# One step of a two-layer hybrid SSD, attention and LRU model

A Trainium2 kernel in Tile, and a series of changes to it. Each change is traced through the code, then its result is given.

The kernel keeps the residual stream `X` for 128 prompt and 512 sample tokens in SBUF and runs two layers over it, with mixers, gated convolution feed-forwards and modulation by maps that `Mods` streams in. Weight tiles rotate through `Weights`: a sync-queue DMA fills `wraw`, ScalarE writes the high part `whi`, GpSimd writes the low part `wlo`, and `mm3` accumulates three TensorE products of high and low parts in PSUM. `start()` loads constants, inputs and parameters, transposes the tokens, normalises them and feeds the first `gemm` through the generator `blocks()`. All semaphores come from the recorded accesses of each tile, and a tile's slot is reused only after its last accessor, with `bufs` slots per tag. A small clock with `tick`, `after` and `spawn` decides the order in which the Python code issues background work.

## The inputs

The reference program's inputs, by name, type and shape:

~~~text
x_prompt: float32 [1, 128, 1024]
x_sample: float32 [1, 512, 1024]
c: float32 [1, 1024]
cache_attn_k: float32 [1, 1, 256, 8, 2, 64]
cache_attn_v: float32 [1, 1, 256, 8, 128]
state_ssd_fwd: float32 [1, 1, 16, 64, 64]
state_ssd_bwd: float32 [1, 1, 16, 64, 64]
state_lru_fwd: float32 [1, 1, 1024]
state_lru_bwd: float32 [1, 1, 1024]
c_ctx: float32 [1024]
w_mod: float32 [2, 1024, 6144]
b_mod: float32 [2, 6144]
norm_mix_g: float32 [2, 1024]
norm_ffn_g: float32 [2, 1024]
ssd_attn_w_in: float32 [1, 1024, 5408]
ssd_conv_w: float32 [1, 4, 1280]
ssd_conv_b: float32 [1, 1280]
ssd_a_log: float32 [1, 2, 16]
ssd_dt_bias: float32 [1, 2, 16]
ssd_d: float32 [1, 16]
ssd_norm_g: float32 [1, 1024]
diff_lambda: float32 [1, 4, 64]
diff_norm_g: float32 [1, 128]
ssd_attn_w_out: float32 [1, 2048, 1024]
lru_w_in: float32 [1, 1024, 2048]
lru_conv_w: float32 [1, 4, 1024]
lru_conv_b: float32 [1, 1024]
lru_wa: float32 [1, 2, 16, 64, 64]
lru_ba: float32 [1, 2, 1024]
lru_wx: float32 [1, 2, 16, 64, 64]
lru_bx: float32 [1, 2, 1024]
lru_lambda: float32 [1, 2, 1024]
lru_w_out: float32 [1, 1024, 1024]
ffn_w_up: float32 [2, 1024, 5632]
ffn_conv_w: float32 [2, 3, 5632]
ffn_conv_b: float32 [2, 5632]
ffn_w_down: float32 [2, 2816, 1024]
final_norm_g: float32 [1024]
~~~

## The kernel

This version passes the check below. Parts that the changes do not touch are left out, as marked.

~~~python
import heapq
import math
from contextlib import ExitStack
import concourse.bass as bass
import concourse.tile as tile
from concourse import mybir
from concourse._compat import with_exitstack
F32 = mybir.dt.float32
F32R = mybir.dt.float32r
AF = mybir.ActivationFunctionType
OP = mybir.AluOpType
AX = mybir.AxisListType.X
D = 1024
KD = D // 128
NP = 128
NS = 512
GAP = 2
S0 = NP + GAP
NT = S0 + NS
HALF = 322
OFF = 512 - HALF
EPS = 1e-6
D_FF = 2816
NF = D_FF // 128
HEADS = 8
PAST = 256
SWAP16 = list(range(16, 32)) + list(range(16))
CHUNKS = [(0, NP)] + [(S0 + 128 * i, S0 + 128 * (i + 1)) for i in range(NS // 128)]
STREAMS = ((0, slice(0, NP)), (1, slice(S0, NT)))
HALVES = ((0, HALF), (HALF, NT))
FF_CHUNKS = (5, 5, 4, 4, 4)
LRU = (9, 9, 23, 2, 10, 7, 9, 3)
class Core:
    pass
class Weights:
    def __init__(self, nc, pool, items):
        self.nc, self.pool, self.items = nc, pool, items
        self.loaded = self.parted = self.next = 0
        self.raw, self.parts = {}, {}
        self.n_raw, self.n_part = 3, 3
    def pump(self):
        while self.loaded < len(self.items) and self.loaded < self.parted + self.n_raw:
            ap, kt, w = self.items[self.loaded]
            t = self.pool.tile([128, 8, 128], F32, name="wraw", tag="wraw", bufs=self.n_raw)[:, :kt, :w]
            self.nc.sync.dma_start(t, ap.rearrange("(k p) c -> p k c", p=128))
            self.raw[self.loaded] = t
            self.loaded += 1
    def ahead(self):
        self.pump()
        while self.parted < len(self.items) and self.parted < self.next + self.n_part:
            ap, kt, w = self.items[self.parted]
            raw = self.raw.pop(self.parted)
            hi = self.pool.tile([128, 8, 128], F32R, name="whi", tag="whi", bufs=self.n_part)[:, :kt, :w]
            lo = self.pool.tile([128, 8, 128], F32R, name="wlo", tag="wlo", bufs=self.n_part)[:, :kt, :w]
            self.nc.scalar.copy(hi, raw)
            self.nc.gpsimd.tensor_sub(lo, raw, hi.bitcast(F32))
            self.parts[self.parted] = (hi, lo)
            self.parted += 1
            self.pump()
    def get(self):
        if self.next >= self.parted:
            self.ahead()
        p = self.parts.pop(self.next)
        self.next += 1
        return p
class Mods:
    def __init__(self, nc, pool, todo):
        self.nc, self.pool, self.todo = nc, pool, todo
        self.loaded = self.next = 0
        self.raw = {}
        self.n_first, self.first = 0, None
        self.late = None
    def pump(self):
        while self.loaded < len(self.todo):
            first = self.loaded < self.n_first
            if self.loaded >= (self.next + 16 if first else max(self.next, self.n_first) + 2):
                break
            ap = self.todo[self.loaded][0]
            w = ap.shape[-1]
            pool, n = (self.first, 16) if first else (self.pool, 2)
            t = pool.tile([128, w], F32, name="mraw", tag="mraw", bufs=n)
            self.nc.sync.dma_start(t, ap)
            self.raw[self.loaded] = t
            self.loaded += 1
    def flush(self):
        if self.late:
            f, self.late = self.late, None
            f()
    def step(self):
        self.flush()
        if self.next < len(self.todo):
            self.todo[self.next][1](self.raw.pop(self.next))
            self.next += 1
            self.pump()
@with_exitstack
def tile_hybrid_step(ctx: ExitStack, tc: tile.TileContext, a, o):
# ... lines 97 to 100 left out
    PSUM = bass.MemoryType.PSUM
    const = ctx.enter_context(tc.tile_pool(name="const", bufs=1))
    keep = ctx.enter_context(tc.tile_pool(name="keep", bufs=1))
    wpool = ctx.enter_context(tc.tile_pool(name="weights", bufs=1))
    dpool = ctx.enter_context(tc.tile_pool(name="scratch", bufs=1, space=bass.MemoryType.DRAM))
    ident = const.tile([128, 128], F32, name="ident")
    tri = const.tile([128, 2, 128], F32, name="tri")
    ones = const.tile([128, 128], F32, name="ones")
    zeros = const.tile([128, 32], F32, name="zeros")
    expo = const.tile([128, 8], F32, name="expo")
    X = keep.tile([128, KD, NT], F32, name="X")
    hhi = [keep.tile([128, NT], F32R, name=f"hhi{i}") for i in range(KD)]
    hlo = [keep.tile([128, NT], F32R, name=f"hlo{i}") for i in range(KD)]
    k.sq = keep.tile([128, NT], F32, name="sq")
    PAR = []
    def rows(name, ap, n):
        PAR.append((name, ap, n))
    def vec(ap):
        return ap.rearrange("(r c) -> r c", c=128)
    rows("b_mod0", vec(a["b_mod"][0]), 48)
    rows("g_mix0", vec(a["norm_mix_g"][0]), 8)
    rows("g_ffn0", vec(a["norm_ffn_g"][0]), 8)
    rows("ssd_cw", a["ssd_conv_w"][0].rearrange("k (t c) -> (k t) c", c=128), 40)
    rows("ssd_cb", vec(a["ssd_conv_b"][0]), 10)
    rows("ssd_g", vec(a["ssd_norm_g"][0]), 8)
    rows("diff_g", vec(a["diff_norm_g"][0]), 1)
    rows("ffn_cw0", a["ffn_conv_w"][0].rearrange("k (t c) -> (k t) c", c=128), 132)
    rows("ffn_cb0", vec(a["ffn_conv_b"][0]), 44)
    rows("b_mod1", vec(a["b_mod"][1]), 48)
    rows("g_mix1", vec(a["norm_mix_g"][1]), 8)
    rows("g_ffn1", vec(a["norm_ffn_g"][1]), 8)
    rows("lru_cw", a["lru_conv_w"][0].rearrange("k (t c) -> (k t) c", c=128), 32)
    rows("lru_cb", vec(a["lru_conv_b"][0]), 8)
    rows("lru_ba", a["lru_ba"][0].rearrange("d (t c) -> (d t) c", c=128), 16)
    rows("lru_bx", a["lru_bx"][0].rearrange("d (t c) -> (d t) c", c=128), 16)
# ... lines 136 to 138 left out
    rows("ffn_cw1", a["ffn_conv_w"][1].rearrange("k (t c) -> (k t) c", c=128), 132)
    rows("ffn_cb1", vec(a["ffn_conv_b"][1]), 44)
    rows("g_fin", vec(a["final_norm_g"]), 8)
    total = sum(n for _, _, n in PAR)
    nblk = (total + 127) // 128
    PC = const.tile([128, nblk * 128], F32, name="PC")
    pcol = {}
    def par(name, i=0, n=1):
        return PC[:, pcol[name] + i:pcol[name] + i + n]
    nc.vector.memset(ones, 1.0)
    nc.vector.memset(zeros, 0.0)
    nc.gpsimd.memset(expo, -0.5)
    nc.vector.memset(X[:, :, NP:S0], 0.0)
    for t in hhi + hlo:
        nc.scalar.copy(t[:, NP:S0], zeros[:, :GAP])
    modc = [const.tile([128, 2, 48], F32, name=f"modc{l}") for l in range(2)]
    acol = [[const.tile([128, 2, KD], F32, name=f"acol{l}{w}") for w in range(2)] for l in range(2)]
    scp = const.tile([128, KD, 32], F32, name="scp")
    acc_pool = ctx.enter_context(tc.tile_pool(name="acc", bufs=1))
    def fma(out, in0, scalar, in1, op0=OP.mult, op1=OP.add, **kw):
        nc.vector.scalar_tensor_tensor(out, in0, scalar, in1, op0=op0, op1=op1, **kw)
    def make_mod(l, part, kt, half=None):
        j0, nj = (0, 4) if half is None else (2 * half, 2)
        np_ = 32 * nj
        def run(raw):
            if half is None:
                m = small()
            elif kt == 0:
# ... lines 167 to 169 left out
            for j in range(nj):
                nc.tensor.matmul(m[32 * j:32 * j + 32, :256], scp[:, kt, :], raw[:, j * 256:(j + 1) * 256],
                                 start=half is None or kt == 0, stop=half is None or kt == KD - 1)
            if half is not None and kt < KD - 1:
                return
            if half is not None or kt == 0:
                k.macc = acc_pool.tile([128, 256], F32, name="macc", tag="macc", bufs=2)
                nc.vector.tensor_copy(k.macc[:np_], m[:np_, :256])
            else:
                nc.vector.tensor_add(k.macc, k.macc, m[:, :256])
            if kt == KD - 1:
                M.late = lambda acc=k.macc: finish(acc)
        def finish(acc):
            t2 = small()
            for t in range(2):
                nc.tensor.transpose(t2[:, np_ * t:np_ * t + np_], acc[:np_, 128 * t:128 * t + 128], ident[:np_, :np_])
            tv = t2[:, :2 * np_].rearrange("p (t j r) -> p j t r", t=2, j=nj)
            i0, n = 8 * part + 2 * j0, 2 * nj
# ... lines 188 to 191 left out
            if part in (1, 4):
                g = par(("g_mix" if part == 1 else "g_ffn") + str(l), 2 * j0, n)
                for s in range(2):
                    fma(acol[l][part // 4][:, s, 2 * j0:2 * j0 + n], modc[l][:, s, i0:i0 + n], 1.0, g,
                        op0=OP.add, op1=OP.mult)
        return run
    items = []
    def add_w(ap, r0, kt, c0, w=128):
        items.append((ap[r0:r0 + 128 * kt, c0:c0 + w], kt, w))
    def map_rows(l, part, kt, c0, w):
        return a["w_mod"][l, kt * 128:(kt + 1) * 128, part * 1024 + c0:part * 1024 + c0 + w]
    todo = [(map_rows(0, part, kt, 512 * half, 512), make_mod(0, part, kt, half))
            for half in range(2) for part in (1, 0) for kt in range(KD)]
    n_first = len(todo)
    todo += [(map_rows(l, part, kt, 0, 1024), make_mod(l, part, kt))
             for l in range(2) for part in range(6) if l or part > 1 for kt in range(KD)]
    mctx = ExitStack()
    M = Mods(nc, mctx.enter_context(tc.tile_pool(name="maps", bufs=1, side="right")), todo)
# ... lines 210 to 225 left out
    def early(c):
        return FF_CHUNKS[c] - 1 if 0 < c < len(FF_CHUNKS) - 1 else FF_CHUNKS[c]
# ... lines 228 to 234 left out
        def ups(c, j0, j1):
            for j in range(starts[c] + j0, starts[c] + j1):
                add_w(up, 0, 8, 128 * j)
                add_w(up, 0, 8, D_FF + 128 * j)
        def downs(c):
            for n in range(8):
                add_w(dn, 128 * starts[c], FF_CHUNKS[c], 128 * n)
# ... lines 242 to 256 left out
    W = Weights(nc, wpool, items)
    k.bg, k.events, k.clock, k.count = [], [], 0, 0
    def after(n, f):
        heapq.heappush(k.events, (k.clock + n, k.count, f))
        k.count += 1
    def tick(n=1):
        k.clock += n
        while k.events and k.events[0][0] <= k.clock:
            heapq.heappop(k.events)[2]()
        for e in list(k.bg):
            e[1] -= n
            while e[1] <= 0:
                try:
                    e[1] += next(e[0])
                except StopIteration:
                    k.bg.remove(e)
                    break
    def spawn(gen):
        e = [gen, 0]
        k.bg.append(e)
        return e
    def until(cond):
        while not cond():
            assert k.bg or k.events
            tick(1)
    def drain(*es):
        until(lambda: not any(e in k.bg for e in es))
    def mm3(ps, w, x, c0, c1, p0, start, stop):
        (whi, wlo), (xhi, xlo) = w, x
        nc.tensor.matmul(ps[:whi.shape[-1], p0:p0 + c1 - c0], whi, xhi[:, c0:c1], start=start, stop=False)
        nc.tensor.matmul(ps[:whi.shape[-1], p0:p0 + c1 - c0], whi, xlo[:, c0:c1], start=False, stop=False)
        nc.tensor.matmul(ps[:whi.shape[-1], p0:p0 + c1 - c0], wlo, xhi[:, c0:c1], start=False, stop=stop)
    def wk(w, kt):
        return w[0][:, kt], w[1][:, kt]
    def wide():
        return k.psum.tile([128, 1024], F32, name="wide", tag=k.wide_tag, bufs=k.wide_bufs)
    def gemm(xs, n=1, n_k=None):
        n_k = n_k or len(xs)
        W.ahead()
        ws, ps = [], []
        for _ in range(n):
            ws.append(W.get())
            ps.append(wide())
        for kt, x in enumerate(xs):
            for w, p in zip(ws, ps):
                for c0, c1 in HALVES:
                    mm3(p, wk(w, kt), x, c0, c1, OFF + c0, kt == 0, kt == n_k - 1)
                tick(2)
        M.step()
        W.ahead()
        return [p[:, OFF:OFF + NT] for p in ps]
    H = list(zip(hhi, hlo))
    def split_into(pair, src, n0=0, n1=NT, lo_eng=None):
        hi, lo = pair
        nc.scalar.copy(hi[:, n0:n1], src)
        (lo_eng or nc.vector).tensor_sub(lo[:, n0:n1], src, hi[:, n0:n1].bitcast(F32))
    def conv(pool, ps, cw, cb, ntaps, t, nt, tag, bufs):
        out = pool.tile([128, NT], F32, name=tag, tag=tag, bufs=bufs)
        conv_into(out, ps, cw, cb, ntaps, t, nt)
        return out
    def conv_into(out, ps, cw, cb, ntaps, t, nt):
        left = ntaps // 2
        nc.scalar.activation(out, ps, AF.Identity, scale=par(cw, left * nt + t), bias=par(cb, t))
        for j in range(ntaps):
            s = j - left
            if s < 0:
                fma(out[:, -s:], ps[:, :NT + s], par(cw, j * nt + t), out[:, -s:])
            elif s > 0:
                fma(out[:, :NT - s], ps[:, s:], par(cw, j * nt + t), out[:, :NT - s])
    def square_acc(src, first):
        if first:
            nc.scalar.activation(k.sq, src, AF.Square)
        else:
            t = k.tmp.tile([128, NT], F32, name="sqt", tag=k.sq_tag, bufs=k.n_sqt)
            nc.scalar.activation(t, src, AF.Square)
            nc.vector.tensor_add(k.sq, k.sq, t)
    def mtile(tag=None):
        if tag is None:
            tag = k.m_tags.pop(0)
            k.m_tags.append(tag)
        return k.psum.tile([128, 512], F32, name="mt", tag=tag, bufs=1)
    def small():
        return mtile("m" if k.narrow else None)
    def rstd_cols():
        m = mtile()
        for c, (c0, c1) in enumerate(CHUNKS):
            nc.tensor.matmul(m[:, 16 * c:16 * c + 16], k.sq[:, c0:c1], ones[:, :16], start=True, stop=True)
        v = acc_pool.tile([128, 5], F32, name="msq", tag="msq", bufs=2)
        nc.vector.tensor_scalar(v, m[:, 0:80:16], 1.0 / D, EPS, op0=OP.mult, op1=OP.add)
        r = acc_pool.tile([128, 5], F32, name="rstd", tag="rstd", bufs=2)
        nc.gpsimd.tensor_tensor(r, v, expo[:, :5], op=OP.pow)
        return r
    def rstd_rows():
        r = rstd_cols()
        if k.wide_tag == "s":
            w = wide()
            rs, rp = w[:, 512:], w[:, :512]
        else:
            rs, rp = mtile(), mtile()
        for c in range(5):
            out = rp[:, :128] if c == 0 else rs[:, 128 * (c - 1):128 * c]
            nc.tensor.matmul(out, r[:, c:c + 1].to_broadcast([128, 128]), ident, start=True, stop=True)
        return rp[:, :128], rs
    def normed(src, A, B):
        rr = rstd_rows()
        ts = {}
        def low(kt):
            t = ts.pop(kt)
            if kt % 2 or not B:
                (nc.gpsimd if kt % 2 else nc.vector).tensor_sub(hlo[kt], t, hhi[kt].bitcast(F32))
                return
            for s, cols in STREAMS:
                fma(hlo[kt][:, cols], t[:, cols], B(s, kt), hhi[kt][:, cols].bitcast(F32), op0=OP.add, op1=OP.subtract)
        for kt in range(KD):
            t = ts[kt] = k.tmp.tile([128, NT], F32, name="sqt", tag=k.sq_tag, bufs=k.n_sqt)
            if kt % 2 or not B:
                nc.gpsimd.memset(t[:, NP:S0], 0.0)
            for s, cols in STREAMS:
                fma(t[:, cols], rr[s], A(s, kt), src[:, kt, cols], op0=OP.mult, op1=OP.mult)
                if B and kt % 2:
                    nc.scalar.activation(t[:, cols], t[:, cols], AF.Identity, bias=B(s, kt))
                elif B:
# ... lines 379 to 381 left out
            if kt:
                low(kt - 1)
        low(KD - 1)
    def modulated(l, which):
        normed(X, lambda s, kt: acol[l][which][:, s, kt:kt + 1],
               lambda s, kt: modc[l][:, s, 24 * which + kt:24 * which + kt + 1])
    def add_gated(ps, n, l, part):
        for s, cols in STREAMS:
            fma(X[:, n, cols], ps[:, cols], modc[l][:, s, 8 * part + n:8 * part + n + 1], X[:, n, cols])
    k.n_sqt, k.sq_tag = 3, "sqt"
    def psum_plan(pool, narrow):
        k.psum = pool
        k.m_tags = ["m", "o"]
        k.narrow = narrow
        k.wide_tag, k.wide_bufs = ("s", 2) if narrow else ("g", 3)
    sctx = ExitStack()
    def small_loads():
        pool = sctx.enter_context(tc.tile_pool(name="state", bufs=1, side="right"))
        dtb = pool.tile([128, 32], F32, name="dtb")
        nega = pool.tile([128, 32], F32, name="nega")
        dcol = pool.tile([128, 8], F32, name="dcol")
        def bcast(ap, n):
            return bass.AP(tensor=ap.tensor, offset=ap.offset, ap=[[0, 128], [1, n]])
        nc.gpsimd.dma_start(dtb, bcast(a["ssd_dt_bias"], 32))
        nc.gpsimd.dma_start(nega, bcast(a["ssd_a_log"], 32))
        for s in range(2):
            d = a["ssd_d"]
            nc.gpsimd.dma_start(dcol[64 * s:64 * s + 64],
                                bass.AP(tensor=d.tensor, offset=d.offset + s, ap=[[0, 64], [2, 8]]))
        ends = []
        for d, nm in enumerate(("state_ssd_fwd", "state_ssd_bwd")):
            t = pool.tile([128, 4, 2, 64], F32, name=f"ends{d}")
            for g in range(2):
                nc.gpsimd.dma_start(t[:, :, g], a[nm][0, 0, 8 * g:8 * g + 8].rearrange("(j h) p n -> (h p) j n", j=4))
            ends.append(t)
        return dtb, nega, dcol, ends
    xd = dpool.tile([128, KD, NT], F32, name="xd")
    def start():
        with ExitStack() as st:
            pool = st.enter_context(tc.tile_pool(name="p0", bufs=1))
            M.first = pool
            crow = pool.tile([16, 128], F32, name="crow")
            nc.sync.dma_start(ident, a["k_const"][:, 0:128])
            nc.sync.dma_start(crow[0:8], vec(a["c"][0]))
            nc.sync.dma_start(crow[8:16], vec(a["c_ctx"]))
            xt = pool.tile([128, 5, D], F32, name="xt")
            for c in range(5):
                nc.sync.dma_start(xt[:, c], a["x_sample"][0, 128 * c - 128:128 * c] if c else a["x_prompt"][0])
            prow = [pool.tile([128, 128], F32, name=f"prow{i}") for i in range(nblk)]
            if total % 128:
                nc.gpsimd.memset(prow[-1], 0.0)
            at = 0
            loads = []
            for name, ap, n in PAR:
                pcol[name] = at
                i = 0
                while i < n:
                    b, r = divmod(at + i, 128)
                    m = min(n - i, 128 - r)
                    loads.append((b, prow[b][r:r + m], ap[i:i + m]))
                    i += m
                at += n
            def param_loads(eng, blocks):
                for b, dst, ap in loads:
                    if b in blocks:
                        eng.dma_start(dst, ap)
            def params(b):
                m = k.psum.tile([128, 512], F32, name="pp", tag="g", bufs=2)
                nc.tensor.transpose(m[:, :128], prow[b], ident)
                nc.vector.tensor_copy(PC[:, 128 * b:128 * b + 128], m[:, :128])
            M.pump()
            param_loads(nc.scalar, (0,))
            W.pump()
            m = mtile("m")
            nc.tensor.transpose(m[:, :16], crow, ident[:16, :16])
            th = pool.tile([128, 16], F32, name="th")
            nc.scalar.activation(th, m[:, :16], AF.Tanh, scale=0.5)
            s2 = pool.tile([128, 16], F32, name="s2")
            fma(s2, th, 1.0, m[:, :16], op0=OP.add, op1=OP.mult)
            nc.vector.memset(scp, 0.0)
            nc.vector.tensor_scalar(scp[:, :, 0:2], s2.rearrange("p (s k) -> p k s", s=2), 0.5, None, op0=OP.mult)
            xn = pool.tile([128, KD, NT], F32, name="xn")
            sums = pool.tile([128, 5], F32, name="sums")
            rs = pool.tile([128, 5], F32, name="rs")
            def unit_rows(c):
                c0, c1 = CHUNKS[c]
                m = k.psum.tile([128, 512], F32, name="rr", tag="g", bufs=2)
                nc.tensor.matmul(m[:, :128], rs[:, c:c + 1].to_broadcast([128, 128]), ident, start=True, stop=True)
                nc.vector.tensor_mul(xn[:, :, c0:c1], X[:, :, c0:c1], m[:, None, :128].to_broadcast([128, KD, 128]))
            for c, (c0, c1) in enumerate(CHUNKS):
                junk = pool.tile([128, D], F32, name="junk", tag="junk", bufs=1)
                if c % 2:
                    fma(junk, xt[:, c], 1.0, xt[:, c], op0=OP.mult, op1=OP.mult, accum_out=sums[:, c:c + 1])
                else:
                    nc.scalar.activation(junk, xt[:, c], AF.Square, accum_out=sums[:, c:c + 1])
                nc.vector.tensor_scalar(rs[:, c:c + 1], sums[:, c:c + 1], 1.0 / D, EPS, op0=OP.mult, op1=OP.add)
                nc.gpsimd.tensor_tensor(rs[:, c:c + 1], rs[:, c:c + 1], expo[:, :1], op=OP.pow)
                g = wide()
                for kt in range(KD):
                    nc.tensor.transpose(g[:, 128 * kt:128 * kt + 128], xt[:, c, 128 * kt:128 * kt + 128], ident)
                nc.scalar.copy(X[:, :, c0:c1], g.rearrange("p (k t) -> p k t", k=KD))
                if c:
                    unit_rows(c - 1)
                if c == 2:
                    params(0)
                for _ in range(3 * (c > 0)):
                    M.step()
            unit_rows(4)
            def scaled(kt):
                t = pool.tile([128, NT], F32, name="xs", tag="xs", bufs=2)
                nc.gpsimd.memset(t[:, NP:S0], 0.0)
                for s, cols in STREAMS:
                    A, B = acol[0][0][:, s, kt:kt + 1], modc[0][:, s, kt:kt + 1]
                    nc.scalar.activation(hhi[kt][:, cols], xn[:, kt, cols], AF.Identity, scale=A, bias=B)
                    nc.vector.tensor_scalar(t[:, cols], xn[:, kt, cols], A, B, op0=OP.mult, op1=OP.add)
                (nc.gpsimd if kt % 2 else nc.vector).tensor_sub(hlo[kt], t, hhi[kt].bitcast(F32))
            def blocks():
                for half in range(2):
                    while M.next < 16 + 16 * half:
                        M.step()
                    M.flush()
                    for kt in range(4 * half, 4 * half + 4):
                        scaled(kt)
                    if half == 0:
                        param_loads(nc.sync, range(1, nblk))
                        nc.gpsimd.dma_start(tri, a["k_const"][:, 128:384].rearrange("p (a b) -> p a b", a=2))
                        k.given = small_loads()
                    else:
                        nc.scalar.dma_start(xd, X)
                        for b in range(1, nblk):
                            params(b)
                    for kt in range(4 * half, 4 * half + 4):
                        yield H[kt]
            return gemm(blocks(), 2, KD)
    def softplus(pool, out, x, sign, n):
        t = pool.tile([128, 4, n], F32, name="sp", tag="xw", bufs=1)
        ax, e, z, p = [t[:, i] for i in range(4)]
        nc.scalar.activation(ax, x, AF.Abs)
        nc.scalar.activation(e, ax, AF.Exp, scale=-1.0)
        nc.vector.tensor_scalar(ax, e, 2.0, None, op0=OP.add)
        nc.vector.reciprocal(z, ax)
        nc.vector.tensor_mul(z, z, e)
        nc.vector.tensor_mul(ax, z, z)
        nc.vector.tensor_scalar(p, ax, 1.0 / 15, None, op0=OP.mult)
        for c in (13, 11, 9, 7, 5, 3):
            fma(p, p, 1.0 / c, ax, op0=OP.add, op1=OP.mult)
        fma(p, p, 1.0, z, op0=OP.add, op1=OP.mult)
        nc.vector.tensor_scalar(e, x, float(sign), 0.0, op0=OP.mult, op1=OP.max)
        fma(out, p, 2.0, e, op0=OP.mult, op1=OP.add)
    def half_unit(xs, evac):
        W.ahead()
        w = W.get()
        for c0, c1 in HALVES:
            ps = k.psum.tile([128, 512], F32, name="gh", tag="g", bufs=2)
            for kt, x in enumerate(xs):
                mm3(ps, wk(w, kt), x, c0, c1, 0, kt == 0, kt == len(xs) - 1)
                tick(1)
            evac(ps[:, :c1 - c0], c0, c1)
        M.step()
        W.ahead()
    lam_init = 0.8 - 0.6 * math.exp(0.0)
    def to_tokens(T, src, t):
        g = wide()
        for c, (c0, c1) in enumerate(CHUNKS):
            nc.tensor.transpose(g[:, 128 * c:128 * c + 128], src[:, c0:c1], ident)
        nc.scalar.copy(T[:, :, 128 * t:128 * t + 128], g[:, :640].rearrange("p (c f) -> p c f", c=5))
    def ssd(ctx2, ps):
        pool = k.tmp = ctx2.enter_context(tc.tile_pool(name="ssd", bufs=1))
        order = [0, 4, 1, 5, 2, 6, 3, 7]
        dtb, nega, dcol, ends = k.given
        nc.scalar.activation(nega, nega, AF.Exp)
        nc.vector.tensor_scalar(nega, nega, -1.0, None, op0=OP.mult)
        BT = conv(pool, ps[0], "ssd_cw", "ssd_cb", 4, 8, 10, "E", 4)
        CT = conv(pool, ps[1], "ssd_cw", "ssd_cb", 4, 9, 10, "CT", 1)
        nc.scalar.activation(BT, BT, AF.Silu)
        nc.scalar.activation(CT, CT, AF.Silu)
        dtT = pool.tile([32, NT], F32, name="dtT", tag="dtT")
        def dt_out(p, c0, c1):
            nc.scalar.copy(dtT[:, c0:c1], p[:32])
        half_unit(H, dt_out)
        dt = pool.tile([128, 160], F32, name="dt")
        acs = pool.tile([128, 160], F32, name="acs")
        wst = pool.tile([128, 160], F32, name="wst")
        cd = pool.tile([128, 5, 2, 8], F32, name="cd")
        Btok = pool.tile([128, 5, 128], F32, name="Btok")
        CBm = pool.tile([128, 5, 2, 2, 128], F32, name="CBm")
        acsT = pool.tile([32, 640], F32, name="acsT", tag="dtT")
        ad = dpool.tile([32, 640], F32, name="ad")
        xtk, zt, Ms, Cs = {}, {}, {}, {}
        k.y_done = 0
        def col(v, c, d, t, h):
            i = 32 * c + 16 * d + 2 * t + h
            return v[:, i:i + 1]
        def prep():
# ... lines 576 to 578 left out
            x = pool.tile([128, 160], F32, name="dA")
# ... lines 580 to 621 left out
        def heads(t, d, n, part, c0, nt):
            src = ad[16 * d + 2 * t:16 * d + 2 * t + 2, c0:]
            nc.sync.dma_start(part, bass.AP(tensor=src.tensor, offset=src.offset, ap=[[0, n], [640, 2], [1, nt]]))
        def mask_terms():
# ... lines 626 to 628 left out
            def load(t):
                es = []
                for d in range(2):
                    e = pool.tile([128, 2, 640], F32, name="E", tag="E", bufs=4)
                    heads(t, d, 128, e, 0, 640)
                    es.append(e)
                pend[t] = es
            load(order[0])
            for i, t in enumerate(order):
# ... lines 638 to 656 left out
                if i % 2 == 0:
# ... lines 658 to 660 left out
                    for d in range(2):
                        q = pool.tile([128, 2, 512], F32, name="Cs", tag="Cs", bufs=2)
# ... lines 663 to 670 left out
                mm = Ms[t] = pool.tile([128, 2, 640], F32, name="M", tag="M", bufs=2)
                nc.gpsimd.tensor_add(mm, es[0], es[1])
                yield 3
        def y_terms():
            for i in range(4):
# ... lines 676 to 678 left out
                S = [[None] * 5, [None] * 5]
                ms = []
                for d in range(2):
                    xw = pool.tile([128, 2, 5, 2, 64], F32, name="xw", tag="xw", bufs=1)
# ... lines 683 to 694 left out
                    fin = pool.tile([128, 128], F32, name="fin", tag="fin", bufs=2)
# ... lines 696 to 700 left out
                    s = S[d][cs[1]] = pool.tile([128, 128], F32, name="S", tag="S", bufs=12)
                    nc.vector.tensor_copy(s, m2[:, :128])
                    nc.scalar.copy(ends[d][:, i], m2[:, 128:256].rearrange("p (g n) -> p g n", g=2))
                    for n in range(1, 4):
                        c, c2 = cs[n], (cs[n] + 1 if d == 0 else cs[n] - 1)
                        s = S[d][c2] = pool.tile([128, 128], F32, name="S", tag="S", bufs=12)
# ... lines 707 to 744 left out
        def tokens(t):
            g = wide()
            for c, (c0, c1) in enumerate(CHUNKS):
                nc.tensor.transpose(g[:, 128 * c:128 * c + 128], X[:, t, c0:c1], ident)
            x = pool.tile([128, 5, 128], F32, name="xtk", tag="xtk", bufs=4)
            nc.scalar.copy(x, g[:, :640].rearrange("p (c f) -> p c f", c=5))
            xtk[t] = x
        for what, t in plan:
# ... lines 753 to 758 left out
            else:
                until(lambda: k.z_done >= n_z - 1)
                z = pool.tile([128, NT], F32, name="zt", tag="zt", bufs=2)
                def z_out(p, c0, c1):
                    nc.scalar.activation(z[:, c0:c1], p, AF.Silu)
# ... lines 764 to 777 left out
    def attention(ctx2, OT):
        pool = k.tmp = ctx2.enter_context(tc.tile_pool(name="att", bufs=1))
        k.n_sqt = 2
        k.m_tags = ["m"]
        rope = pool.tile([128, 2, NS], F32, name="rope")
        nc.sync.dma_start(rope, a["k_rope"].rearrange("p (a t) -> p a t", a=2))
        lp = pool.tile([128, 4, 64], F32, name="lp")
        d = a["diff_lambda"]
        nc.gpsimd.dma_start(lp, bass.AP(tensor=d.tensor, offset=d.offset, ap=[[0, 128], [64, 4], [1, 64]]))
        lv = pool.tile([128, 2], F32, name="lv")
        ls = pool.tile([128, 64], F32, name="ls")
# ... lines 789 to 791 left out
        nlam = pool.tile([128, 1], F32, name="nlam")
        nc.vector.tensor_sub(nlam, lv[:, 1:2], lv[:, 0:1])
        nc.vector.tensor_scalar(nlam, nlam, -lam_init, None, op0=OP.add)
        subg = pool.tile([128, 1], F32, name="subg")
        nc.vector.tensor_scalar(subg, par("diff_g"), 1.0 - lam_init, None, op0=OP.mult)
        def rope_split(f, nm):
            sw = pool.tile([128, NS], F32, name="sw", tag="sw", bufs=2)
            nc.vector.stream_shuffle(sw, f, SWAP16)
            nc.gpsimd.tensor_mul(sw, sw, rope[:, 1])
            nc.vector.tensor_mul(f, f, rope[:, 0])
            nc.vector.tensor_add(f, f, sw)
            hi = pool.tile([128, NS], F32R, name=nm + "hi", tag=nm + "hi", bufs=2)
            lo = pool.tile([128, NS], F32R, name=nm + "lo", tag=nm + "lo", bufs=2)
            split_into((hi, lo), f, 0, NS)
            return hi, lo
        def project(h):
            st = Core()
            pk = pool.tile([128, 2, 128], F32, name="pk", tag="pk", bufs=2)
            st.pv = pool.tile([128, 2, 128], F32, name="pv", tag="pv", bufs=2)
            nc.gpsimd.dma_start(pk, a["cache_attn_k"][0, 0, :, h].rearrange("(i p) c d -> p i (c d)", p=128))
            nc.gpsimd.dma_start(st.pv, a["cache_attn_v"][0, 0, :, h].rearrange("(i p) e -> p i e", p=128))
            for nm in "qk":
                f = pool.tile([128, NS], F32, name="f", tag="f", bufs=2)
                fp = pool.tile([128, NP], F32, name="fp" + nm, tag="fp" + nm, bufs=2)
                def out(p, c0, c1):
                    if c0 == 0:
                        nc.scalar.copy(fp, p[:, :NP])
                        nc.scalar.copy(f[:, :c1 - S0], p[:, S0:c1])
                    else:
                        nc.scalar.copy(f[:, c0 - S0:], p)
# ... lines 822 to 824 left out
                if nm == "k":
# ... lines 826 to 829 left out
                    hi = pool.tile([128, PAST], F32R, name="pkhi", tag="pkhi", bufs=2)
                    lo = pool.tile([128, PAST], F32R, name="pklo", tag="pklo", bufs=2)
                    split_into((hi, lo), m[:, :PAST], 0, PAST)
                    nk = pool.tile([128, 128], F32, name="nk", tag="nk", bufs=2)
# ... lines 834 to 836 left out
            f = pool.tile([128, NT], F32, name="vf", tag=k.sq_tag, bufs=k.n_sqt)
            def outv(p, c0, c1):
                nc.scalar.copy(f[:, c0:c1], p)
            half_unit(H, outv)
            st.v = pool.tile([128, 5, 128], F32, name="v", tag="v", bufs=2)
# ... lines 842 to 850 left out
        def softmax_part(s, p, mx, sm):
            nc.vector.reduce_max(mx, s, axis=AX)
            nc.vector.tensor_scalar(mx, mx, -0.125, None, op0=OP.mult)
            nc.scalar.activation(p, s, AF.Exp, bias=mx, scale=0.125, accum_out=sm)
        def soften(p, sm, n):
            r = pool.tile([128, 2], F32, name="rs", tag="rs", bufs=2)
            nc.vector.reciprocal(r, sm)
            nc.vector.tensor_mul(r[:, 1:2], r[:, 1:2], nlam)
            nc.vector.tensor_scalar(p[0][:, :n], p[0][:, :n], r[:, 0:1], None, op0=OP.mult)
            fma(p[0][:, :n], p[1][:, :n], r[:, 1:2], p[0][:, :n])
        def stats():
            return [pool.tile([128, 2], F32, name=n, tag=n, bufs=2) for n in ("mx", "sm")]
        def scores(u, c):
# ... lines 864 to 879 left out
            p = pool.tile([128, NS + PAST], F32, name="p", tag="p", bufs=4)
# ... lines 881 to 884 left out
        def flip(u):
# ... lines 886 to 889 left out
            pt = pool.tile([128, 6, 128], F32, name="pt", tag="pt", bufs=2)
# ... lines 891 to 895 left out
        def values(u):
            st, j, pt = sts[u[0]], u[1], u[5]
            if j in (0, 4):
                st.o = k.psum.tile([128, 512], F32, name="oo", tag="o", bufs=1)
            if j == 4:
                nc.tensor.matmul(st.o[:, :128], pt[:, 0], st.v[:, 0], start=True, stop=True)
                return
            for i in range(6):
                v = st.v[:, 1 + i] if i < 4 else st.pv[:, i - 4]
                nc.tensor.matmul(st.o[:, 128 * j:128 * j + 128], pt[:, i], v, start=i == 0, stop=i == 5)
        def normalize(src, n):
            w = 128 * n
            sq = pool.tile([128, 512], F32, name="osq", tag="sw", bufs=2)
            v = pool.tile([128, 4], F32, name="ov", tag="ov", bufs=2)
            on = pool.tile([128, 512], F32, name="on", tag="on", bufs=1)
# ... lines 911 to 917 left out
            return on
        def place(on, n, dst):
            m = mtile()
            for j in range(n):
                nc.tensor.transpose(m[:, 128 * j:128 * j + 128], on[:, 128 * j:128 * j + 128], ident)
            nc.scalar.activation(dst, m[:, :128 * n], AF.Copy, scale=subg)
# ... lines 924 to 957 left out
        def residual(n, last):
            def out(p, c0, c1):
                for s, cols in STREAMS:
                    b0, b1 = max(c0, cols.start), min(c1, cols.stop)
                    if b0 < b1:
                        fma(X[:, n, b0:b1], p[:, b0 - c0:b1 - c0], modc[0][:, s, 16 + n:17 + n], X[:, n, b0:b1])
            half_unit(H, out)
            if last:
                square_acc(X[:, n], n == 0)
# ... lines 967 to 975 left out
    with ExitStack() as ev:
        psum_plan(ev.enter_context(tc.tile_pool(name="ps1", bufs=1, space=PSUM)), True)
# ... lines 978 to 980 left out
        evp = ev.enter_context(tc.tile_pool(name="ev", bufs=1))
        OT = evp.tile([128, KD, NT], F32, name="OT")
        with ExitStack() as c2:
            attention(c2, OT)
    def ffn(l, final=None):
        with ExitStack() as st:
            psum_plan(st.enter_context(tc.tile_pool(name=f"psf{l}", bufs=1, space=PSUM)), False)
            pool = k.tmp = st.enter_context(tc.tile_pool(name=f"ffn{l}", bufs=1))
            modulated(l, 1)
            hid, vals = {}, {}
            def up_out(j, gate, ps):
# ... lines 992 to 997 left out
                hi = pool.tile([128, NT], F32R, name="hidh", tag="hidh", bufs=9)
                lo = pool.tile([128, NT], F32R, name="hidl", tag="hidl", bufs=9)
# ... lines 1000 to 1003 left out
            def up(n):
                js = [ups.pop(0) for _ in range(n)]
                for (j, g), ps in zip(js, gemm(H, n)):
                    up_out(j, g, ps)
            def down(c, last):
                xs = [hid.pop(j) for j in range(ffn_starts[c], ffn_starts[c] + FF_CHUNKS[c])]
                for n in range(8):
                    ps = gemm(xs, 1)[0]
                    for s, cols in STREAMS:
                        fma(X[:, n, cols], ps[:, cols], modc[l][:, s, 40 + n:41 + n], X[:, n, cols])
                    if last:
                        square_acc(X[:, n], n == 0)
                        if final:
                            final(n)
# ... lines 1018 to 1030 left out
    def odd():
        with ExitStack() as st:
            psum_plan(st.enter_context(tc.tile_pool(name="psl", bufs=1, space=PSUM)), False)
            pool = k.tmp = st.enter_context(tc.tile_pool(name="lru", bufs=1))
            k.n_sqt, k.sq_tag = 4, "t0"
            bd = [pool.tile([128, 2, 2, 128], F32, name=f"bd{i}") for i in range(2)]
            for b in bd:
                nc.gpsimd.memset(b, 0.0)
            cols = pool.tile([128, 6, 2, 8], F32, name="lcols")
# ... lines 1040 to 1046 left out
            last = pool.tile([128, 2, 8], F32, name="last")
            def col(i, d, t):
                return cols[:, i, d, t:t + 1]
            def gates_in(t):
                b = bd[t % 2]
                for i, nm in enumerate(("lru_wa", "lru_wx")):
                    for s in range(2):
                        r = slice(64 * s, 64 * s + 64)
                        nc.sync.dma_start(b[r, :, i, r], a[nm][0, :, 2 * t + s].rearrange("d k j -> k d j"))
            def tmp(tag, bufs=1):
                return pool.tile([128, NT], F32, name=tag, tag=tag, bufs=bufs)
            gys = {}
            def recur(t, ps):
                xr = conv(pool, ps, "lru_cw", "lru_cb", 4, t, 8, "xr", 3)
                v = Core()
                def parts():
                    v.xp = (pool.tile([128, NT], F32R, name="xh", tag="xh", bufs=2),
                            pool.tile([128, NT], F32R, name="xl", tag="xl", bufs=2))
                    split_into(v.xp, xr)
                def blocks():
                    b = bd[t % 2]
                    v.bh = pool.tile([128, 2, 2, 128], F32R, name="bh", tag="bh", bufs=2)
                    v.bl = pool.tile([128, 2, 2, 128], F32R, name="bl", tag="bl", bufs=2)
                    nc.scalar.copy(v.bh, b)
                    nc.gpsimd.tensor_sub(v.bl, b, v.bh.bitcast(F32))
                    if t < 6:
                        gates_in(t + 2)
# ... lines 1074 to 1084 left out
                def decay(d):
                    t1 = hs[d][0]
                    inv, e = tmp("inv", 2), tmp("e", 4)
                    nc.scalar.activation(inv, t1, AF.Exp, scale=col(s4, d, t), bias=col(s4, d, t))
                    nc.scalar.activation(t1, t1, AF.Tanh, scale=col(s2, d, t), bias=col(s2, d, t))
                    hs[d] += [inv, e]
                def forms(d):
                    t1, t2, inv, e = hs[d]
                    fma(t2, t2, 1.0, xr, op0=OP.add, op1=OP.mult)
                    nc.vector.tensor_scalar(inv, inv, 0.5, 0.5, op0=OP.mult, op1=OP.add)
                    fma(e, t1, 1.0, inv, op0=OP.subtract, op1=OP.mult)
                    fma(inv, e, 2.0, inv, op0=OP.add, op1=OP.mult)
                    nc.gpsimd.tensor_mul(t2, t2, inv)
                    fma(e, t1, 1.0, inv, op0=OP.add, op1=OP.mult)
                def roots():
                    for t1, t2, inv, e in hs:
                        nc.scalar.activation(t1, t1, AF.Sqrt, scale=-1.0)
                    for t1, t2, inv, e in hs:
                        nc.gpsimd.tensor_mul(t2, t2, t1)
                        nc.gpsimd.memset(e[:, NP:S0], 0.0)
                        nc.gpsimd.memset(t2[:, NP:S0], 0.0)
# ... lines 1106 to 1116 left out
                def gated():
                    fma(gys[t], hs[0][0], 0.5, gys[t], op0=OP.mult, op1=OP.mult)
                    k.scanned = t + 1
# ... lines 1120 to 1132 left out
            def gelu(t, ps):
                g = gys[t] = tmp("gy", 8)
                nc.scalar.activation(g, ps, AF.Square)
                c = math.sqrt(2 / math.pi)
                nc.vector.tensor_scalar(g, g, c * 0.044715, c, op0=OP.mult, op1=OP.add)
                nc.vector.tensor_mul(g, g, ps)
                after(5, lambda: nc.scalar.activation(g, g, AF.Tanh))
                after(7, lambda: fma(g, g, 1.0, ps, op0=OP.add, op1=OP.mult))
# ... lines 1141 to 1162 left out
            lt = pool.tile([16, 128], F32, name="lt")
# ... lines 1164 to 1173 left out
    with ExitStack() as fin:
        fp = fin.enter_context(tc.tile_pool(name="fin", bufs=1, side="right"))
        yt = fp.tile([128, 5, D], F32, name="yt")
        wait = []
        def final(n):
# ... lines 1179 to 1191 left out
            xg = k.tmp.tile([128, NT], F32, name="xg", tag=k.sq_tag, bufs=k.n_sqt)
            nc.scalar.activation(xg, X[:, n], AF.Copy, scale=par("g_fin", n))
            wait.append((n, xg))
        ffn(1, final)
_INS = ["x_prompt", "x_sample", "c", "cache_attn_k", "cache_attn_v", "state_ssd_fwd", "state_ssd_bwd",
# ... lines 1197 to 1201 left out
_OUTS = [("y_prompt", (1, 128, 1024)), ("y_sample", (1, 512, 1024)), ("new_attn_k", (1, 1, 128, 8, 2, 64)),
# ... lines 1203 to 1218 left out
def kernel(**inputs):
# ... lines 1220 to 1228 left out
    for name, x in given.items():
        arrays[f"in_{name}_dram"] = x
        args[name] = nc.dram_tensor(f"in_{name}_dram", x.shape, _mybir.dt.from_np(x.dtype), kind="ExternalInput").ap()
    for name, shape in _OUTS:
        outs[name] = nc.dram_tensor(f"out_{name}_dram", shape, F32, kind="ExternalOutput").ap()
# ... lines 1234 to 1238 left out
~~~

## The check

Each version is built for the chip and then run in the instruction-level simulator with its race detector on. The run must end, and the outputs must be finite and agree with the reference within bounds. A version can fail by a data race (a PSUM bank conflict among them), a semaphore race, a deadlock, NaN or inf, wrong values, a read of memory that it has not written, or a refusal by the build. The simulator fills memory that was never written with NaN and refuses most reads of bytes that still belong to an earlier tile. Tile gives a tile its slot at its first write; tiles of one tag take their slots in the order in which the code first writes them, while other ready work may be reordered; a deadlock over slots is found when the kernel is built.

## Change 1, to the kernel above

~~~diff
--- before.py
+++ after.py
@@ -145,6 +145,7 @@
     pcol = {}
     def par(name, i=0, n=1):
         return PC[:, pcol[name] + i:pcol[name] + i + n]
+    nc.scalar.dma_start(ident, a["k_const"][:, 0:128])
     nc.vector.memset(ones, 1.0)
     nc.vector.memset(zeros, 0.0)
     nc.gpsimd.memset(expo, -0.5)
@@ -421,9 +422,8 @@
             pool = st.enter_context(tc.tile_pool(name="p0", bufs=1))
             M.first = pool
             crow = pool.tile([16, 128], F32, name="crow")
-            nc.sync.dma_start(ident, a["k_const"][:, 0:128])
-            nc.sync.dma_start(crow[0:8], vec(a["c"][0]))
-            nc.sync.dma_start(crow[8:16], vec(a["c_ctx"]))
+            nc.scalar.dma_start(crow[0:8], vec(a["c"][0]))
+            nc.scalar.dma_start(crow[8:16], vec(a["c_ctx"]))
             xt = pool.tile([128, 5, D], F32, name="xt")
             for c in range(5):
                 nc.sync.dma_start(xt[:, c], a["x_sample"][0, 128 * c - 128:128 * c] if c else a["x_prompt"][0])
~~~

The change moves the load of `ident` to the top of the kernel on the scalar queue and issues the two `crow` loads from the scalar queue too. Two things are to be checked: whether every transpose and matmul that reads `ident` is ordered after its single remaining load, and whether both row ranges of `crow` have landed before the transpose that reads all 16 rows.

`ident` comes from the pool `const` with `bufs=1` and keeps its bytes to the end. Its one writer is now `nc.scalar.dma_start(ident, a["k_const"][:, 0:128])`, issued ahead of every instruction of `start()`, from the same source columns. The readers in `start()`, such as `nc.tensor.transpose(m[:, :16], crow, ident[:16, :16])`, the chunk transposes and the matmul of `unit_rows`, all come later in the code, and so do those of the layers. The dependency is taken from the accesses to the tile, not from the queue. Each reader therefore waits for the load's full completion count.

`vec(a["c"][0])` and `vec(a["c_ctx"])` give 1024 / 128 = 8 rows each. The two loads fill rows 0 to 7 and 8 to 15, which are disjoint and together are the whole `[16, 128]` tile. The transpose reads all 16 partitions, so it overlaps both writes and waits for both completions. Ahead of these loads the printed code gives ScalarE the load of `ident`, which waits for nothing, and the gap copies, which wait for `nc.vector.memset(zeros, 0.0)`, and that memset waits for nothing. No wait is circular.

Verdict: it passes the check.

Result: the version passed the check.

## Change 2, on top of change 1

~~~diff
--- before.py
+++ after.py
@@ -427,31 +427,27 @@
             xt = pool.tile([128, 5, D], F32, name="xt")
             for c in range(5):
                 nc.sync.dma_start(xt[:, c], a["x_sample"][0, 128 * c - 128:128 * c] if c else a["x_prompt"][0])
+            for _ in range(16):
+                M.pump()
             prow = [pool.tile([128, 128], F32, name=f"prow{i}") for i in range(nblk)]
             if total % 128:
                 nc.gpsimd.memset(prow[-1], 0.0)
             at = 0
-            loads = []
             for name, ap, n in PAR:
                 pcol[name] = at
                 i = 0
                 while i < n:
                     b, r = divmod(at + i, 128)
                     m = min(n - i, 128 - r)
-                    loads.append((b, prow[b][r:r + m], ap[i:i + m]))
+                    nc.sync.dma_start(prow[b][r:r + m], ap[i:i + m])
                     i += m
                 at += n
-            def param_loads(eng, blocks):
-                for b, dst, ap in loads:
-                    if b in blocks:
-                        eng.dma_start(dst, ap)
+            W.pump()
+            M.pump()
             def params(b):
                 m = k.psum.tile([128, 512], F32, name="pp", tag="g", bufs=2)
                 nc.tensor.transpose(m[:, :128], prow[b], ident)
                 nc.vector.tensor_copy(PC[:, 128 * b:128 * b + 128], m[:, :128])
-            M.pump()
-            param_loads(nc.scalar, (0,))
-            W.pump()
             m = mtile("m")
             nc.tensor.transpose(m[:, :16], crow, ident[:16, :16])
             th = pool.tile([128, 16], F32, name="th")
@@ -463,30 +459,24 @@
             xn = pool.tile([128, KD, NT], F32, name="xn")
             sums = pool.tile([128, 5], F32, name="sums")
             rs = pool.tile([128, 5], F32, name="rs")
-            def unit_rows(c):
-                c0, c1 = CHUNKS[c]
-                m = k.psum.tile([128, 512], F32, name="rr", tag="g", bufs=2)
-                nc.tensor.matmul(m[:, :128], rs[:, c:c + 1].to_broadcast([128, 128]), ident, start=True, stop=True)
-                nc.vector.tensor_mul(xn[:, :, c0:c1], X[:, :, c0:c1], m[:, None, :128].to_broadcast([128, KD, 128]))
             for c, (c0, c1) in enumerate(CHUNKS):
                 junk = pool.tile([128, D], F32, name="junk", tag="junk", bufs=1)
                 if c % 2:
                     fma(junk, xt[:, c], 1.0, xt[:, c], op0=OP.mult, op1=OP.mult, accum_out=sums[:, c:c + 1])
                 else:
                     nc.scalar.activation(junk, xt[:, c], AF.Square, accum_out=sums[:, c:c + 1])
-                nc.vector.tensor_scalar(rs[:, c:c + 1], sums[:, c:c + 1], 1.0 / D, EPS, op0=OP.mult, op1=OP.add)
-                nc.gpsimd.tensor_tensor(rs[:, c:c + 1], rs[:, c:c + 1], expo[:, :1], op=OP.pow)
                 g = wide()
                 for kt in range(KD):
                     nc.tensor.transpose(g[:, 128 * kt:128 * kt + 128], xt[:, c, 128 * kt:128 * kt + 128], ident)
                 nc.scalar.copy(X[:, :, c0:c1], g.rearrange("p (k t) -> p k t", k=KD))
-                if c:
-                    unit_rows(c - 1)
-                if c == 2:
-                    params(0)
-                for _ in range(3 * (c > 0)):
-                    M.step()
-            unit_rows(4)
+                nc.vector.tensor_scalar(rs[:, c:c + 1], sums[:, c:c + 1], 1.0 / D, EPS, op0=OP.mult, op1=OP.add)
+                nc.gpsimd.tensor_tensor(rs[:, c:c + 1], rs[:, c:c + 1], expo[:, :1], op=OP.pow)
+                m = k.psum.tile([128, 512], F32, name="rr", tag="g", bufs=2)
+                nc.tensor.matmul(m[:, :128], rs[:, c:c + 1].to_broadcast([128, 128]), ident, start=True, stop=True)
+                nc.vector.tensor_mul(xn[:, :, c0:c1], X[:, :, c0:c1], m[:, None, :128].to_broadcast([128, KD, 128]))
+            nc.gpsimd.dma_start(tri, a["k_const"][:, 128:384].rearrange("p (a b) -> p a b", a=2))
+            k.given = small_loads()
+            W.ahead()
             def scaled(kt):
                 t = pool.tile([128, NT], F32, name="xs", tag="xs", bufs=2)
                 nc.gpsimd.memset(t[:, NP:S0], 0.0)
@@ -496,17 +486,14 @@
                     nc.vector.tensor_scalar(t[:, cols], xn[:, kt, cols], A, B, op0=OP.mult, op1=OP.add)
                 (nc.gpsimd if kt % 2 else nc.vector).tensor_sub(hlo[kt], t, hhi[kt].bitcast(F32))
             def blocks():
+                params(0)
                 for half in range(2):
-                    while M.next < 16 + 16 * half:
+                    for _ in range(16):
                         M.step()
                     M.flush()
                     for kt in range(4 * half, 4 * half + 4):
                         scaled(kt)
                     if half == 0:
-                        param_loads(nc.sync, range(1, nblk))
-                        nc.gpsimd.dma_start(tri, a["k_const"][:, 128:384].rearrange("p (a b) -> p a b", a=2))
-                        k.given = small_loads()
-                    else:
                         nc.scalar.dma_start(xd, X)
                         for b in range(1, nblk):
                             params(b)
~~~

The change issues all parameter loads at the start on the sync queue, folds `unit_rows` into the chunk loop, and moves `params`, `small_loads` and the chunk loop's `M.step` calls. Two things are to be checked: whether `params(0)` fills `PC` before any `finish` reads it, and whether 16 steps and a flush per half complete the `acol` and `modc` columns that `scaled` reads.

The first seven `PAR` entries hold 48 + 8 + 8 + 40 + 10 + 8 + 1 = 123 rows and `ffn_cw0` adds five, so the loads fill `prow[0]`; `b_mod0` and `g_mix0` are its rows 0 to 55. `params(0)` opens `blocks()`. No `M.step()` is issued before it, since `gemm` pulls its blocks ahead of its own `M.step()`. A `finish` runs only from `flush`, after a step with `kt` 7. The write of `PC` thus precedes every such read, and the recorded accesses order them.

`todo` holds, per half, parts 1 and 0 with eight `kt` each, which is 16 entries. The two loops run entries 0 to 15 and 16 to 31. The ninth step flushes part 1 and `M.flush()` flushes part 0. With `j0` equal to `2 * half` and `n` equal to 4, these are columns `4 * half` to `4 * half + 3`, exactly those `scaled` reads.

The added `W.ahead()` makes pairs 0 to 2 for three slots. The call in `gemm` finds `parted` equal to `next + 3` and adds none.

Verdict: it passes the check.

Result: the version passed the check.

## Change 3, to the kernel above

~~~diff
--- before.py
+++ after.py
@@ -487,6 +487,7 @@
                 for _ in range(3 * (c > 0)):
                     M.step()
             unit_rows(4)
+            params(0)
             def scaled(kt):
                 t = pool.tile([128, NT], F32, name="xs", tag="xs", bufs=2)
                 nc.gpsimd.memset(t[:, NP:S0], 0.0)
@@ -500,6 +501,8 @@
                     while M.next < 16 + 16 * half:
                         M.step()
                     M.flush()
+                    if half == 0:
+                        W.ahead()
                     for kt in range(4 * half, 4 * half + 4):
                         scaled(kt)
                     if half == 0:
~~~

The change repeats `params(0)` after `unit_rows(4)` and calls `W.ahead()` in `blocks()` before the first half's `scaled` calls. Two things are to be checked: whether the second write of `PC` block 0 holds the same values and is ordered against its readers, and whether new `whi` and `wlo` tiles can get slots while the opening `gemm` still needs two earlier pairs.

`prow[0]` is written once, by `param_loads(nc.scalar, (0,))`, and nothing changes it between the call at `c == 2` and the call after `unit_rows(4)`. Both calls transpose the same rows into columns 0 to 127 of `PC`, so the values are equal. The second copy is a recorded write of the same bytes; it waits for earlier readers, and later readers wait for it. This place is sound.

For the weights, `gemm` has first run `W.ahead()`, so `parted` is 3, and two `W.get()` calls, so `next` is 2. All three `whi` slots hold pairs 0 to 2, and items 3 to 5 hold the three `wraw` slots. The call in `blocks()` sees 3 < 5 and issues the copy for pair 3 on ScalarE, in front of `scaled`. The kernel runs under `tc.manual_schedule()`, so ScalarE keeps the order in which the code is written, and `hhi[0]` is written only after this copy. The copy needs a slot of pair 0 or 1, whose `mm3` matmuls need `hhi[0]`: the circle is closed. Item 6's load waits too, since item 3 is held until the copy and the `tensor_sub` behind it have read it. The build deadlocks.

Verdict: it deadlocks.

Result: the version deadlocked.

~~~text
DeadlockException: Deadlock detected!
Tile whi_403 (needed by I-405, InstTensorCopy from kernel.py::55) is waiting for a slot of tag 'whi' (without tag= or offset=, a tile's tag is its name) of pool 'weights' (bufs=3); all of that tag's slots are held by whi_356, whi_362, whi_368.
Tile wraw_407 (needed by I-408, InstDMACopy from kernel.py::45) is waiting for a slot of tag 'wraw' (without tag= or offset=, a tile's tag is its name) of pool 'weights' (bufs=3); all of that tag's slots are held by wraw_360, wraw_366, wraw_372.
If the tiles on a line above must be live at the same time, raise bufs= for their tag or give some of them another tag.
  line 1237, in kernel: with _tile.TileContext(nc) as tc:
~~~
